# A change to a kernel

A Trainium2 kernel in raw Bass. Each change is traced through the code before it is run; then its result is given, and at the end why.

## The inputs

From the reference program:

~~~python
D_MODEL = 1024
BATCH = 1
SEQ = 256
DEPTH = 2
CHUNK = 64
N_META = 16
Q_BLOCK = 128
EPS = 1e-6
ROPE_THETA = 10000.0
RET_HEADS = 4
RET_QK_DIM = 128
RET_V_DIM = 128
RET_QK_W = RET_HEADS * RET_QK_DIM
RET_WIDTH = RET_HEADS * RET_V_DIM
MLA_HEADS = 4
MLA_NOPE = 128
MLA_ROPE = 64
MLA_V = 128
MLA_Q_RANK = 256
MLA_KV_RANK = 128
MLA_WIDTH = MLA_HEADS * MLA_V
MIX_WIDTH = RET_WIDTH + MLA_WIDTH
IN_SIZES = (RET_QK_W, RET_QK_W, RET_WIDTH, RET_WIDTH, MLA_Q_RANK, MLA_KV_RANK, MLA_ROPE)
D_IN = sum(IN_SIZES)
IN_SPLITS = tuple(int(s) for s in np.cumsum(IN_SIZES)[:-1])
D_FF = 3584
N_EXPERTS = 8
TOP_K = 2
N_DENSE = (DEPTH + 1) // 2
N_MOE = DEPTH // 2
kernel_name = "hybrid_retention_mla_moe_chunk_causal"
_drawn_inputs = setup_inputs
def setup_inputs(seed: int = 0) -> dict:
    key = jax.random.key(seed)
    ks = jax.random.split(key, 24)
    f32 = jnp.float32
    def nrm(k, shape, fan_in):
        return jax.random.normal(k, shape, f32) * (fan_in ** -0.5)
    def gain(k, shape):
        return 1.0 + 0.02 * jax.random.normal(k, shape, f32)
    return {
        "x": jax.random.normal(ks[0], (BATCH, SEQ, D_MODEL), f32),
        "meta_tokens": jax.random.normal(ks[1], (N_META, D_MODEL), f32),
        "attn_norm": gain(ks[2], (DEPTH, D_MODEL)),
        "w_in": nrm(ks[3], (DEPTH, D_MODEL, D_IN), D_MODEL),
        "q_norm": gain(ks[4], (DEPTH, MLA_Q_RANK)),
        "w_uq": nrm(ks[5], (DEPTH, MLA_Q_RANK, MLA_HEADS * (MLA_NOPE + MLA_ROPE)), MLA_Q_RANK),
        "kv_norm": gain(ks[6], (DEPTH, MLA_KV_RANK)),
        "w_ukv": nrm(ks[7], (DEPTH, MLA_KV_RANK, MLA_HEADS * (MLA_NOPE + MLA_V)), MLA_KV_RANK),
        "ret_out_gain": gain(ks[8], (DEPTH, RET_WIDTH)),
        "mla_out_gain": gain(ks[9], (DEPTH, MLA_WIDTH)),
        "w_out": nrm(ks[10], (DEPTH, MIX_WIDTH, D_MODEL), MIX_WIDTH),
        "ffn_norm": gain(ks[11], (DEPTH, D_MODEL)),
        "dense_w_gate": nrm(ks[12], (N_DENSE, D_MODEL, D_FF), D_MODEL),
        "dense_w_up": nrm(ks[13], (N_DENSE, D_MODEL, D_FF), D_MODEL),
        "dense_w_down": nrm(ks[14], (N_DENSE, D_FF, D_MODEL), D_FF),
        "router_w": nrm(ks[15], (N_MOE, D_MODEL, N_EXPERTS), D_MODEL),
        "moe_w_gate": nrm(ks[16], (N_MOE, N_EXPERTS, D_MODEL, D_FF), D_MODEL),
        "moe_w_up": nrm(ks[17], (N_MOE, N_EXPERTS, D_MODEL, D_FF), D_MODEL),
        "moe_w_down": nrm(ks[18], (N_MOE, N_EXPERTS, D_FF, D_MODEL), D_FF),
        "final_norm": gain(ks[19], (D_MODEL,)),
    }
def setup_inputs(seed=0):
    import zlib
    import numpy as np
    out = dict(_drawn_inputs(seed))
    spreads = {}
    factors = {'ret_out_gain': 4.641, 'final_norm': 8.163, 'q_norm': 3.572, 'ffn_norm': 3.396}
    for name, (base, spread) in spreads.items():
        noise = np.random.default_rng([zlib.crc32(name.encode()), seed]).standard_normal(out[name].shape)
        drawn = base * np.exp(spread * noise) if base else spread * noise
        out[name] = __import__('jax').numpy.asarray(drawn.astype(out[name].dtype))
    for name, factor in factors.items():
        out[name] = (out[name] * factor).astype(out[name].dtype)
    return out
~~~

## The kernel

This version passes the check below. Parts that the changes do not touch are left out, as marked.

~~~python
from contextlib import ExitStack
import numpy as np
import concourse.bass as bass
from concourse import mybir
F32 = mybir.dt.float32
F32R = mybir.dt.float32r
I32 = mybir.dt.int32
ALU = mybir.AluOpType
ACT = mybir.ActivationFunctionType
AX = mybir.AxisListType
P = 128
D = 1024
DK = D // P
META = 16
FRAMES = 256
L = META + FRAMES
CHUNK = 64
EPS = 1e-6
HEADS = 4
QR, KVR = 256, 128
ROPE = 64
SCALE = (P + ROPE) ** -0.5
DFF = 3584
EXPERTS = 8
CAP = 128
BIG = 1e30
SCRATCH = 13632
GAIN_AT = 10144
# ... lines 29 to 37 left out
CHUNKS = DFF // 256
FFN_UNITS = 3 * CHUNKS
# ... lines 40 to 44 left out
ROUNDS = FRAMES // CAP
PASSES = ROUNDS * EXPERTS
SLOT_COLS = PASSES + 1
# ... lines 48 to 50 left out
C_ID = 4 * L
C_TRI, C_IOTA = C_ID + P, C_ID + 2 * P
# ... lines 53 to 81 left out
SPLIT_OF = {}
# ... lines 83 to 86 left out
MOE_SPLIT = len(SPLIT_OF)
UNIT_OF = {v: k for k, v in SPLIT_OF.items()} | {MOE_SPLIT + n: MOE_AT + n for n in range(AHEAD)}
def build(nc, stream, h0, gains, router_w, fnorm, consts, out):
    with ExitStack() as ctx:
        def sb(name, shape, dt=F32):
            return ctx.enter_context(nc.sbuf_tensor(name, shape, dt))
        def sem(name):
            return ctx.enter_context(nc.semaphore(name))
# ... lines 95 to 99 left out
        sq3 = sq[:, :].rearrange("p (k t) -> p k t", k=8)
        scratch = sb("scratch", [P, SCRATCH])
        parts = sb("parts", [P, 24 * L], F32R)
        half_a, half_b, half_c = [
            [parts[:, a:a + 4 * L].rearrange("p (k t) -> p k t", k=4) for a in (at, at + 4 * L)] for at in (0, 8 * L, 16 * L)]
        ad = parts[:, 16 * L:24 * L].rearrange("p (b f t) -> p b f t", b=4, f=2)
        ad_hi, ad_lo = [ad[:, 0], ad[:, 1]], [ad[:, 2], ad[:, 3]]
        rows_in_halves = [(half_b, half_c), (half_b, half_a), (half_b, half_a)]
# ... lines 108 to 113 stand in the diff
        c_sb = sb("c_sb", [P, C_COLS])
        rw_sb = sb("rw_sb", [P, DK, EXPERTS])
        rw_gain = sb("rw_gain", [P, DK, EXPERTS])
        ones = sb("ones", [P, P])[:, :]
        warm = sb("warm", [P, 1])
        eps_sb = sb("eps_sb", [P, 1])
        nmx = sb("nmx", [P, HEADS, 3])
        sums = sb("sums", [P, HEADS, 3])
# ... lines 122 to 125 left out
        slot_gate = sb("slot_gate", [P, SLOT_COLS + 1, 1])
        tok_pair = sb("tok_pair", [P, 4, 2], I32)
        tok_slot = sb("tok_slot", [P, 4], I32)
        hn_rows = nc.dram_tensor("hn_rows", (FRAMES, D), F32).ap()
        acc_rows = nc.dram_tensor("acc_rows", (FRAMES + CAP, D), F32).ap()
        slot_rows = nc.dram_tensor("slot_rows", (P * SLOT_COLS, 2), I32).ap()
        at = [0]
        def carve(n):
            a = scratch[:, at[0]:at[0] + n]
            at[0] += n
            assert at[0] <= SCRATCH, at[0]
            return a
        def carve3(a, b):
            return carve(a * b).rearrange("p (a b) -> p a b", a=a)
        qT, kT, rg = carve3(HEADS, L), carve3(HEADS, L), carve3(HEADS, L)
        qn, kn = carve3(HEADS, L), carve3(HEADS, L)
        rv, vm = carve3(3, 512), carve3(3, 512)
        qpe, kpe, ckv, cq = carve3(2, L), carve(L), carve(L), carve3(2, L)
        raw = carve3(3, L)
        turned = rg[:, 0:3, :]
        rot = carve(L)
        std = carve3(HEADS, L)
        STx, STy = carve3(2, DECAY), carve3(2, L)
        at[0] = 0
        a_dense, sil_dense = carve3(2, L), carve3(2, L)
        at[0] = 0
        acc = carve3(2, D)
# ... lines 153 to 160 stand in the diff
        logit, sel, gate = carve3(2, EXPERTS), carve3(2, EXPERTS), carve3(2, EXPERTS)
        cmp_a, cmp_b = carve3(2 * EXPERTS, EXPERTS), carve3(2 * EXPERTS, EXPERTS)
        rank = carve3(2, EXPERTS)
# ... lines 164 to 170 stand in the diff
        gain_row = scratch[:, GAIN_AT:GAIN_AT + D]
        x_rows = scratch[:, GAIN_AT + D:GAIN_AT + 2 * D]
        place = scratch[:, GAIN_AT + 2 * D:GAIN_AT + 2 * D + 2 * EXPERTS].rearrange("p (t e) -> p t e", t=2)
        placed = scratch[:, GAIN_AT + 2 * D + 16:GAIN_AT + 2 * D + 32].rearrange("p (t e) -> p t e", t=2)
        slot_f = scratch[:, GAIN_AT + 2 * D + 32:GAIN_AT + 2 * D + 36].rearrange("p (t i) -> p t i", t=2)
        slot_up = scratch[:, GAIN_AT + 2 * D + 36:GAIN_AT + 2 * D + 40].rearrange("p (t i) -> p t i", t=2)
        fn_sb = scratch[:, GAIN_AT + 2 * D + 40:GAIN_AT + 3 * D + 40]
        bank = [ctx.enter_context(nc.psum_tensor(f"bank{i}", [P, 512], F32)) for i in range(8)]
        slot_in = [sem(f"slot_in{i}") for i in range(MOE_SLOTS)]
        direct_used, split_hi, split_lo, w_used = sem("direct_used"), sem("split_hi"), sem("split_lo"), sem("w_used")
        af_ready, mixf_ready, mix_hi = sem("af_ready"), sem("mixf_ready"), sem("mix_hi")
        first_in, first_hi, first_lo = sem("first_in"), sem("first_hi"), sem("first_lo")
        row_hi, row_ready, sq_summed, mla_read = sem("row_hi"), sem("row_ready"), sem("sq_summed"), sem("mla_read")
        eps_ready, mean_ready, mean_rooted = sem("eps_ready"), sem("mean_ready"), sem("mean_rooted")
        g_done, g_scaled, rg_scaled = sem("g_done"), sem("g_scaled"), sem("rg_scaled")
        a_hi_ready = sem("a_hi_ready")
        const_in, fn_in, out_stored = sem("const_in"), sem("fn_in"), sem("out_stored")
        x_in, gains_in, rw_in = [sem(f"x_in{q}") for q in range(4)], sem("gains_in"), sem("rw_in")
        round_shifted = sem("round_shifted")
        gain_in, rw_ready, tok_sum, tok_std, tokhn_ready = (
            sem("gain_in"), sem("rw_ready"), sem("tok_sum"), sem("tok_std"), sem("tokhn_ready"))
        pack_ready, tok_square = sem("pack_ready"), sem("tok_square")
        ones_set = sem("ones_set")
        sq_ready, ms_done, std_ready, h_added = sem("sq_ready"), sem("ms_done"), sem("std_ready"), sem("h_added")
        out_done, out_free = sem("out_done"), sem("out_free")
        rot_ready, rope_done = sem("rot_ready"), sem("rope_done")
        c_ready = sem("c_ready")
        sc_done, sc_free, p1_ready, exp_done, p2_ready = (
            sem("sc_done"), sem("sc_free"), sem("p1_ready"), sem("exp_done"), sem("p2_ready"))
        pt_done, pt_free, rs_done, decayed = sem("pt_done"), sem("pt_free"), sem("rs_done"), sem("decayed")
        silu_g, mix_ready, wo_done = sem("silu_g"), sem("mix_ready"), sem("wo_done")
        gu_done, silu_done, a_ready, d_done = sem("gu_done"), sem("silu_done"), sem("a_ready"), sem("d_done")
        link_sem = sem("vector_link")
        lg_done, sel_ready, pos_done = sem("lg_done"), sem("sel_ready"), sem("pos_done")
        gexp_in, gexp_out = sem("gexp_in"), sem("gexp_out")
        tok_done, tok_free = sem("tok_done"), sem("tok_free")
        rounds_ready = sem("rounds_ready")
        e_gu, e_silu, e_a = sem("e_gu"), sem("e_silu"), sem("e_a")
        e_af, at_done, e_ahi, e_xhi, y_zero = sem("e_af"), sem("at_done"), sem("e_ahi"), sem("e_xhi"), sem("y_zero")
        ye_ready, sc_out, acc_added = sem("ye_ready"), sem("sc_out"), sem("acc_added")
        gwt_done, gwt_ready, g_ready, gt_done, xg_ready = (
            sem("gwt_done"), sem("gwt_ready"), sem("g_ready"), sem("gt_done"), sem("xg_ready"))
        table_set, table_out, slot_ready, pair_ready, slot_out, table_in = (
            sem("table_set"), sem("table_out"), sem("slot_ready"), sem("pair_ready"), sem("slot_out"), sem("table_in"))
        gates_ready, hn_out, rows_in, rows_set = sem("gates_ready"), sem("hn_out"), sem("rows_in"), sem("rows_set")
# ... lines 216 to 221 stand in the diff
        def gain(c):
            return g_sb[:, c:c + 1]
        def slot(unit):
            return ring[:, unit % SLOTS, :]
        def moe_slot(m):
            s = m % MOE_SLOTS
            return ring[:, s, :] if s < SLOTS else hT[:, :, :].rearrange("p k t -> p (k t)")[:, 0:UNIT]
# ... lines 229 to 253 left out
        def _(sp):
            def load(n, cols=UNIT):
                if n >= SLOTS:
                    old = n - SLOTS
                    if is_direct(old):
                        sp.wait_ge(direct_used, DIRECT_OF[old] + 1)
                    else:
                        sp.wait_ge(split_lo, SPLIT_OF[old] + 1)
                sp.dma_start(ring[:, n % SLOTS, 0:cols], stream[n, :, 0:cols]).then_inc(slot_in[n % SLOTS], 16)
            sp.dma_start(g_sb[:, :], gains).then_inc(gains_in, 16)
            def load_rows(q):
                sp.dma_start(hT[:, 2 * q:2 * q + 2, :], h0[:, 2 * q:2 * q + 2, :]).then_inc(x_in[q], 16)
            def load_half(j):
                c = slice(j * UNIT // 2, (j + 1) * UNIT // 2)
                sp.dma_start(ring[:, 0, c], stream[0, :, c]).then_inc(slot_in[0] if j else first_in, 16)
# ... lines 269 to 275 left out
            sp.dma_start(c_sb[:, :], consts).then_inc(const_in, 16)
            load(2)
            sp.dma_start(rw_sb[:, :, :], router_w).then_inc(rw_in, 16)
            for n in range(3, MOE_AT):
                b = n - ATTN1_AT if n >= ATTN1_AT else n
                load(n, used_cols.get(b, UNIT) if b < ATTN_UNITS else UNIT)
                if n == ATTN1_AT + U_T2:
                    sp.wait_ge(rope_done, 2 * N_ROPES)
                    sp.dma_start(gain_row, fnorm[:, 1, :]).then_inc(gain_in, 16)
            def load_round(r):
                with sp.Fori(0, EXPERTS) as e:
                    it = r * EXPERTS + e
                    for m in range(FFN_UNITS):
                        if m == SLOTS:
                            sp.wait_ge(tok_free, 4)
                        before = SLOTS if 2 <= m < SLOTS else MOE_SLOTS
                        sp.wait_ge(split_lo, it * FFN_UNITS + (MOE_SPLIT + m - before + 1))
                        sp.dma_start(moe_slot(m), stream[e * FFN_UNITS + (MOE_AT + m), :, :]).then_inc(slot_in[m % MOE_SLOTS], 16)
            sp.wait_ge(direct_used, len(DIRECT_OF))
            load_round(0)
            sp.wait_ge(rounds_ready, 1)
            rounds = sp.value_load(rounds_sb[0:1, 0:1], min_val=1, max_val=2)
            with sp.If(rounds > 1):
                with sp.Fori(1, rounds) as r:
                    load_round(r)
            with sp.Else():
                sp.nop()
# ... lines 303 to 312 stand in the diff
            nc.gpsimd.memset(eps_sb[:], EPS).then_inc(ones_set, 1)
            nc.gpsimd.memset(nmx[:], 0.0).then_inc(ones_set, 1)
            nc.gpsimd.memset(sums[:], 1.0).then_inc(ones_set, 1)
            pool.wait_ge(gains_in, 16)
            pool.wait_ge(rw_in, 16)
            g = g_sb[:, G_FFN + DK:G_FFN + 2 * DK].unsqueeze(2).to_broadcast([P, DK, EXPERTS])
            nc.gpsimd.tensor_tensor(rw_gain[:, :, :], rw_sb[:, :, :], g, ALU.mult).then_inc(rw_ready, 1)
            nc.gpsimd.iota(slot_sb[:, :, 0:1], [[0, SLOT_COLS]], base=FRAMES, channel_multiplier=1).then_inc(table_set, 1)
# ... lines 321 to 323 left out
            nc.gpsimd.memset(slot_gate[:, 0:1, :], 0.0).then_inc(table_set, 1)
# ... lines 325 to 328 left out
            pool.dma_start(acc_rows[FRAMES:FRAMES + CAP, :], c_sb[:, 0:D]).then_inc(acc_out, 16)
# ... lines 330 to 332 left out
            pool.dma_start(fn_sb, fnorm[:, 0, :]).then_inc(fn_in, 16)
# ... lines 334 to 345 left out
            nc.gpsimd.tensor_copy(slot_gate[:, 1:SLOT_COLS + 1, :], slot_sb[:, :, 1:2].bitcast(F32)).then_inc(gates_ready, 1)
            pool.wait_ge(gates_ready, 1)
            pool.dma_start(acc_rows[0:FRAMES, :].rearrange("(t p) d -> p t d", t=2), acc[:, :, :]).then_inc(acc_out, 16)
            pool.wait_ge(rows_set, 1)
            pool.wait_ge(hn_out, 16)
            def rows_of(n):
                pool.indirect_dma_start(
                    out=x_rows, out_offset=None, in_=hn_rows,
                    in_offset=bass.IndirectOffsetOnAxis(ap=slot_sb[:, n, 0:1], axis=0),
                    bounds_check=FRAMES - 1, oob_is_err=False).then_inc(rows_in, 16)
            def add_rows(n):
                pool.indirect_dma_start(
                    out=acc_rows, out_offset=bass.IndirectOffsetOnAxis(ap=slot_sb[:, n, 0:1], axis=0),
                    in_=ye, in_offset=None, compute_op=ALU.add).then_inc(acc_out, 16)
            def passes(first):
                for n in range(first, first + EXPERTS):
                    pool.wait_ge(gt_done, 2 * n + 2)
                    rows_of(n + 1)
                    if n:
                        pool.wait_ge(ye_ready, n + 1)
                        add_rows(n - 1)
            def take_back(count):
                pool.wait_ge(acc_out, 32 + 16 * (count - 1))
                pool.dma_start(acc[:, :, :], acc_rows[0:FRAMES, :].rearrange("(t p) d -> p t d", t=2)).then_inc(acc_in, 16)
            passes(0)
            pool.wait_ge(rounds_ready, 1)
            rounds = pool.value_load(rounds_sb[0:1, 0:1], min_val=1, max_val=ROUNDS)
# ... lines 373 to 378 left out
        def _(pe):
# ... lines 380 to 386 left out
            def mm(dst, lhsT, rhs, start, stop, inc=None):
                return release(nc.tensor.matmul(dst, lhsT, rhs, start=start, stop=stop), inc)
            def turn(dst, src, inc=None):
                n = src.shape[0]
                return release(nc.tensor.transpose(dst, src, ident[0:n, 0:n]), inc)
# ... lines 392 to 395 left out
            def keep_clock(count, b=6):
                for _ in range(count):
                    mm(bank[b][:, 0:P], ones, ones, True, True)
# ... lines 399 to 627 left out
            def dense():
                def gate_up(c):
                    for j, kind in enumerate("gu"):
# ... lines 631 to 644 left out
                        used_up.append((w_used, 1))
                        if first:
                            square_sum(1)
                def down(c):
# ... lines 649 to 658 left out
                    used_up.append((w_used, 1))
# ... lines 660 to 664 left out
            def routing():
# ... lines 666 to 668 left out
                mm(b[:, 0:8], tri, sel[:, 0, :], True, True)
                mm(b[:, 8:16], ones, sel[:, 0, :], True, False)
                mm(b[:, 8:16], tri, sel[:, 1, :], False, True)
                mm(b[:, 16:24], ones, sel[:, 0, :], True, False)
                mm(b[:, 16:24], ones, sel[:, 1, :], False, True, pos_done)
            def gather_first():
                pe.wait_ge(tok_free, 4)
                pe.wait_ge(g_ready, 1)
                for d in range(DK):
                    if d % 4 == 0:
                        pe.wait_ge(tokhn_ready, 2 * (d // 4) + 2)
                    for t in range(2):
                        mm(bank[7 - d // 4][:, (d % 4) * CAP:(d % 4 + 1) * CAP], hn_tok[:, t, d * P:(d + 1) * P],
                           G[:, t, :], t == 0, t == 1, gt_done if d % 4 == 3 and t == 1 else None)
            def turn_rows(it):
                pe.wait_ge(rows_in, it * 16 + 16)
# ... lines 685 to 700 stand in the diff
                    pe.wait_ge(split_lo, it * FFN_UNITS + (m + 1))
                    return w_hi[:, m % HSLOTS, :], w_lo[:, m % HSLOTS, :]
                def into(kind, c):
                    dst = bank[(0 if kind == "g" else 2) + c % 2]
                    for i in range(2):
                        w = [x.rearrange("p (k c) -> p k c", k=4) for x in ready((kind, c, i))]
                        for kk in range(4):
# ... lines 708 to 711 left out
                        used_up.append((w_used, 1))
                def turn_hidden(c):
                    pe.wait_ge(e_af, it * MOE_CHUNKS + c + 1)
                    for f in range(4):
                        turn(bank[6 if c < MOE_CHUNKS - 1 else 3][:, f * CAP:(f + 1) * CAP], a_moe[:, f * P:(f + 1) * P],
                             at_done if f == 3 else None)
                def down(c):
                    for i in range(2):
# ... lines 720 to 725 left out
                        for ff in range(2):
                            f = 2 * i + ff
                            a = [x[c % 2][:, f * CAP:(f + 1) * CAP] for x in (ae_hi, ae_lo)]
                            for half in range(2):
                                end = c == MOE_CHUNKS - 1 and f == 3
                                mm3(bank[4 + half][:, :], a, [x[:, ff, half * 512:(half + 1) * 512] for x in w],
                                    c == 0 and f == 0, end, w_used if end and half == 1 else None)
                        if not (c == MOE_CHUNKS - 1 and i == 1):
                            used_up.append((w_used, 1))
                pe.wait_ge(xg_ready, it + 1)
# ... lines 736 to 742 left out
                down(MOE_CHUNKS - 1)
                assert not used_up
            pe.wait_ge(ones_set, 4)
            keep_clock(24)
            attention(0)
            dense()
            attention(1)
# ... lines 750 to 761 stand in the diff
            def high(n):
                arrived(act, UNIT_OF[n])
                if n >= HSLOTS:
                    act.wait_ge(w_used, n - HSLOTS + 1)
                A(w_hi[:, n % HSLOTS, :], slot(UNIT_OF[n]), ACT.Copy).then_inc(split_hi, 1)
            def high_half(j):
                act.wait_ge(slot_in[0] if j else first_in, 16)
                c = slice(j * UNIT // 2, (j + 1) * UNIT // 2)
                A(w_hi[:, 0, c], ring[:, 0, c], ACT.Copy).then_inc(split_hi if j else first_hi, 1)
            def row_high(n, k):
# ... lines 772 to 777 left out
                A(row(n, k)[0], hT[:, k, :], ACT.Copy, scale=row_gain(n, k)).then_inc(row_hi, 1)
            def row_square(k):
                A(sq3[:, k, :], hT[:, k, :], ACT.Square).then_inc(sq_ready, 1)
            def row_root(n):
                act.wait_ge(ms_done, n + 1)
                A(std[:, 3, :], norm_bank(n)[:, 0:L], ACT.Sqrt, bias=eps_sb[:, 0:1], scale=1.0 / D).then_inc(std_ready, 1)
            def rows(n, late=(), mid=()):
# ... lines 785 to 797 left out
                A(warm[:, :], eps_sb[:, :], ACT.Sqrt)
            def attention(layer):
# ... lines 800 to 804 left out
                def keep(name, dst, rows=P, cols=L):
                    A(dst, src(name, rows, cols), ACT.Copy).then_inc(out_free, 1)
                def keep_square(name, dst, sq_dst):
                    s = src(name)
                    A(dst, s, ACT.Copy)
                    A(sq_dst, s, ACT.Square).then_inc(out_free, 1)
                def mean(name, dst, n):
                    A(dst, src(name), ACT.Copy, scale=1.0 / n).then_inc(out_free, 1)
                def root(name, dst, n):
                    A(dst, src(name), ACT.Sqrt, bias=eps_sb[:, 0:1], scale=1.0 / n).then_inc(out_free, 1)
                def keep_raw(name):
# ... lines 816 to 819 left out
                    half = ROPE // 2 if "pe" in name else P // 2
# ... lines 821 to 825 left out
                def exps(h):
                    act.wait_ge(p1_ready, HEADS * layer + h + 1)
                    p = p_of(h)
                    for t, (rows, c0, c1) in enumerate([(P, 0, META + P), (P, META + P, MASK), (META, MASK, MASK + META)]):
                        x = A(p[0:rows, c0:c1], p[0:rows, c0:c1], ACT.Exp, bias=nmx[0:rows, h, t:t + 1], scale=SCALE,
                              accum_out=sums[0:rows, h, t:t + 1])
                    x.then_inc(exp_done, 1)
                def tables(h):
# ... lines 834 to 836 left out
                    A(STy[0:META, h % 2, :], y[0:META, 0:L], ACT.Copy).then_inc(pt_free, 1)
# ... lines 838 to 842 left out
                A(std[:, 2, :], std[:, 3, :], ACT.Square, scale=EPS ** 0.5).then_inc(eps_ready, 1)
# ... lines 844 to 850 left out
                for name in ROPES[2:9]:
                    keep_raw(name)
                    if name == "q1":
                        act.wait_ge(mean_ready, layer + 1)
                        A(std[:, 0:2, :], std[:, 0:2, :], ACT.Sqrt).then_inc(mean_rooted, 1)
# ... lines 856 to 876 left out
                for name in OUTS[OUTS.index("g0"):]:
# ... lines 878 to 897 left out
                    elif name == "bM3":
                        act.wait_ge(mixf_ready, 5 * layer + 1)
                        A(mla_parts[layer][0], qn[:, :, :], ACT.Copy).then_inc(mix_hi, 1)
# ... lines 901 to 904 left out
                for h in range(HEADS):
                    act.wait_ge(mixf_ready, 5 * layer + 2 + h)
                    A(ret_parts[layer][0][:, h, :], qT[:, h, :], ACT.Copy).then_inc(mix_hi, 1)
            def dense():
                for m, (kind, c) in enumerate(FFN_ORDER):
                    n = SPLIT_OF[DENSE_AT] + m + HSLOTS
                    if kind == "u":
                        act.wait_ge(af_ready, c + 1)
                        A(ad_hi[c % 2], a_dense, ACT.Copy).then_inc(a_hi_ready, 1)
# ... lines 914 to 918 left out
            def turn_copies():
                def copy(n):
                    part, t = n // 2, n % 2
                    A(acc[:, t, part * 512:(part + 1) * 512], bank[4 + n][:, :], ACT.Copy).then_inc(tok_free, 1)
                def square(n):
                    part, t = n // 2, n % 2
                    act.wait_ge(tok_done, n + 1)
                    A(sq[:, n * 512:(n + 1) * 512], bank[4 + n][:, :], ACT.Square,
                      accum_out=dev_tok[:, t, part:part + 1]).then_inc(tok_square, 1)
# ... lines 928 to 934 left out
                A(dev_tok[:, :, 2:3], dev_tok[:, :, 2:3], ACT.Sqrt, bias=eps_sb[:, 0:1], scale=1.0 / D).then_inc(tok_std, 1)
                copy(2)
                copy(3)
            def scatter_copy(it):
                act.wait_ge(w_used, it * FFN_UNITS + MOE_SPLIT)
                act.wait_ge(acc_out, it * 16 + 16)
                A(ye[:, 0:512], bank[4][:, :], ACT.Copy, scale=slot_gate[:, it, :])
                A(ye[:, 512:1024], bank[5][:, :], ACT.Copy, scale=slot_gate[:, it, :]).then_inc(ye_ready, 1)
            def take(n):
                for j in range(2):
                    act.wait_ge(gt_done, n * 2 + j + 1)
                    A(x_hi[:, 4 * j:4 * j + 4, :], bank[7 - j][:, :].rearrange("p (a b) -> p a b", a=4), ACT.Copy).then_inc(e_xhi, 1)
            def expert(it):
                def high_of(m):
                    n = MOE_SPLIT + m
                    act.wait_ge(slot_in[m % MOE_SLOTS], it * (16 * FFN_UNITS // MOE_SLOTS) + moe_arrivals(m))
                    act.wait_ge(w_used, it * FFN_UNITS + (n - HSLOTS + 1))
                    A(w_hi[:, n % HSLOTS, :], moe_slot(m), ACT.Copy).then_inc(split_hi, 1)
                def hidden(c):
                    act.wait_ge(at_done, it * MOE_CHUNKS + c + 1)
                    A(ae_hi[c % 2], bank[6 if c < MOE_CHUNKS - 1 else 3][:, :], ACT.Copy).then_inc(e_ahi, 1)
# ... lines 956 to 970 left out
            A(warm[:, :], eps_sb[:, :], ACT.Sqrt)
# ... lines 972 to 990 left out
            high(MOE_SPLIT - 1)
            for n in range(AHEAD):
                high(MOE_SPLIT + n)
            turn_copies()
            act.wait_ge(gexp_in, 1)
            A(v12[:, :, 2:3], v12[:, :, 2:3], ACT.Exp).then_inc(gexp_out, 1)
            A(warm[:, :], eps_sb[:, :], ACT.Silu)
            take(0)
            act.wait_ge(y_zero, 1)
            act.wait_ge(rounds_ready, 1)
            rounds = act.value_load(rounds_sb[0:1, 0:1], min_val=1, max_val=2)
            with act.Fori(0, rounds) as r:
# ... lines 1003 to 1015 stand in the diff
            chain = [0]
            def link(ins, inc=None):
                if inc is not None:
                    ins.then_inc(inc, 1)
                    dve.wait_ge(inc, 1)
                    return
                chain[0] += 1
                ins.then_inc(link_sem, 1)
                dve.wait_ge(link_sem, chain[0])
            def low(n):
                dve.wait_ge(split_hi, n + 1)
                V.tensor_tensor(w_lo[:, n % HSLOTS, :], slot(UNIT_OF[n]), w_hi[:, n % HSLOTS, :].bitcast(F32),
                                ALU.subtract).then_inc(split_lo, 1)
            def low_half(j):
                dve.wait_ge(split_hi if j else first_hi, 1)
                c = slice(j * UNIT // 2, (j + 1) * UNIT // 2)
                V.tensor_tensor(w_lo[:, 0, c], ring[:, 0, c], w_hi[:, 0, c].bitcast(F32),
                                ALU.subtract).then_inc(split_lo if j else first_lo, 1)
            def row_low(n, k):
                dve.wait_ge(row_hi, n * DK + k + 1)
                high_part, low_part = row(n, k)
                V.scalar_tensor_tensor(out=low_part, in0=hT[:, k, :], scalar=row_gain(n, k), in1=high_part.bitcast(F32),
                                       op0=ALU.mult, op1=ALU.subtract).then_inc(row_ready, 1)
            def sum_squares(n):
                dve.wait_ge(sq_ready, n * DK + DK)
                link(V.tensor_tensor(sq3[:, 0:4, :], sq3[:, 0:4, :], sq3[:, 4:8, :], ALU.add))
                link(V.tensor_tensor(sq3[:, 2:4, :], sq3[:, 0:2, :], sq3[:, 2:4, :], ALU.add))
                V.tensor_tensor(sq3[:, 3, :], sq3[:, 2, :], sq3[:, 3, :], ALU.add).then_inc(sq_summed, 1)
            def row_scale(n):
                dve.wait_ge(std_ready, n + 1)
                link(V.reciprocal(r_row[:, :], std[:, 3, :]))
            def attention(layer):
                u0 = base_of(layer)
                b = SPLIT_OF[u0]
                def rope(r):
# ... lines 1051 to 1059 left out
                    V.tensor_tensor(dst, raw[:, r % 3, :], cos, ALU.mult).then_inc(link_sem, 1)
# ... lines 1061 to 1063 left out
                    V.tensor_tensor(rot, turned[:, r % 3, :], sin, ALU.mult).then_inc(rot_ready, 1)
                    dve.wait_ge(link_sem, chain[0])
                    dve.wait_ge(rot_ready, layer * N_ROPES + r + 1)
                    if name == "kpe":
                        link(V.tensor_tensor(dst, dst, rot, ALU.add))
                        V.tensor_tensor(dst, dst, r_row[:, :], ALU.mult).then_inc(rope_done, 1)
                    else:
                        V.tensor_tensor(dst, dst, rot, ALU.add).then_inc(rope_done, 1)
                def latent_norm():
                    dve.wait_ge(mean_rooted, layer + 1)
                    link(V.reciprocal(std[:, 0:2, :], std[:, 0:2, :]))
                    for x, g, s in [(ckv, G_KV + layer, 0), (cq[:, 0, :], G_Q + 2 * layer, 1), (cq[:, 1, :], G_Q + 2 * layer + 1, 1)]:
                        V.scalar_tensor_tensor(out=x, in0=x, scalar=gain(g), in1=std[:, s, :],
                                               op0=ALU.mult, op1=ALU.mult).then_inc(c_ready, 1)
                def mask_max(h):
# ... lines 1079 to 1086 left out
                    V.tensor_scalar(nmx[:, h, :], nmx[:, h, :], -SCALE, None, ALU.mult).then_inc(p1_ready, 1)
# ... lines 1088 to 1094 left out
                def decay(h):
# ... lines 1096 to 1099 left out
                    V.tensor_tensor(STy[0:META, s, :], bank[5 + 2 * s][0:META, 0:L], t2[0:META, h * L:(h + 1) * L],
                                    ALU.mult).then_inc(decayed, 1)
                def rest(j):
# ... lines 1103 to 1107 left out
                    V.tensor_tensor(dst, full, high_part.bitcast(F32), ALU.subtract).then_inc(mix_ready, 1)
# ... lines 1109 to 1118 left out
                V.tensor_tensor(std[:, 0:2, :], std[:, 0:2, :], std[:, 2:3, :].to_broadcast([P, 2, L]), ALU.add).then_inc(mean_ready, 1)
# ... lines 1120 to 1150 left out
                V.reciprocal(sq3[:, 0, :], sq3[:, 0, :]).then_inc(pack_ready, 1)
# ... lines 1152 to 1154 left out
                V.tensor_tensor(rg[:, 0:3, :], rg[:, 0:3, :], r_row[:, :].unsqueeze(1).to_broadcast([P, 3, L]),
                                ALU.mult).then_inc(rg_scaled, 1)
# ... lines 1157 to 1164 left out
                V.tensor_tensor(rg[:, 3, :], rg[:, 3, :], r_row[:, :], ALU.mult).then_inc(rg_scaled, 1)
                dve.wait_ge(out_free, o_("sR", layer) + 1)
                V.reciprocal(sq3[:, 2, :], sq3[:, 2, :]).then_inc(pack_ready, 1)
# ... lines 1168 to 1174 left out
                for h in range(HEADS):
                    dve.wait_ge(out_free, o_(f"bR{h}", layer) + 1)
                    V.tensor_tensor(qT[:, h, :], qT[:, h, :], std[:, h, :], ALU.mult).then_inc(mixf_ready, 1)
# ... lines 1178 to 1181 left out
                for d in range(DK):
# ... lines 1183 to 1186 left out
                    V.tensor_tensor(hT[:, d, p0:L], hT[:, d, p0:L], bank[(d + 4) % 8][:, p0:L], ALU.add).then_inc(h_added, 1)
# ... lines 1188 to 1198 left out
            def dense():
                def add(c, ds):
                    for d in ds:
# ... lines 1202 to 1204 left out
                        V.tensor_tensor(hT[:, d, :], hT[:, d, :], bank[4 + d % 4][:, 0:L], ALU.add).then_inc(h_added, 1)
                for m, (kind, c) in enumerate(FFN_ORDER):
                    n = SPLIT_OF[DENSE_AT] + m + HSLOTS
                    if kind == "g":
                        dve.wait_ge(g_done, c + 1)
                        V.tensor_tensor(sil_dense[:, 0, :], bank[0][:, 0:L], r_row[:, :], ALU.mult)
                        V.tensor_tensor(sil_dense[:, 1, :], bank[1][:, 0:L], r_row[:, :], ALU.mult).then_inc(g_scaled, 1)
                    if kind == "u":
# ... lines 1213 to 1218 left out
                        V.tensor_tensor(a_dense[:, 1, :], bank[3][:, 0:L], sil_dense[:, 1, :], ALU.mult).then_inc(af_ready, 1)
# ... lines 1220 to 1222 left out
                        V.tensor_tensor(ad_lo[c % 2], a_dense, ad_hi[c % 2].bitcast(F32), ALU.subtract).then_inc(a_ready, 1)
# ... lines 1224 to 1227 left out
                for d in range(DK):
                    add(CHUNKS - 1, (d,))
# ... lines 1230 to 1232 left out
            def routing():
                E = EXPERTS
# ... lines 1235 to 1237 left out
                link(x)
                la = logit.unsqueeze(2).to_broadcast([P, 2, E, E])
                lb = logit.unsqueeze(3).to_broadcast([P, 2, E, E])
                low = col(C_LOW, E * E).rearrange("p (a b) -> p a b", a=E).unsqueeze(1).to_broadcast([P, 2, E, E])
                ca, cb = [x.rearrange("p (t a) b -> p t a b", t=2) for x in (cmp_a, cmp_b)]
                V.tensor_tensor(ca, la, lb, ALU.is_gt)
                link(V.tensor_tensor(cb, la, lb, ALU.is_equal))
                link(V.tensor_tensor(cb, cb, low, ALU.mult))
                link(V.tensor_tensor(ca, ca, cb, ALU.add))
                link(V.tensor_reduce(rank, ca, axis=AX.X, op=ALU.add))
                link(V.tensor_scalar(sel, rank, 2.0, None, ALU.is_lt), sel_ready)
                V.tensor_scalar(far, sel, -4096.0, 4096.0, ALU.mult, ALU.add)
                V.tensor_scalar(oh1, rank, 0.0, None, ALU.is_equal)
                link(V.tensor_scalar(oh2, rank, 1.0, None, ALU.is_equal))
                dve.wait_ge(tok_square, 4)
                V.tensor_tensor(dev_tok[:, :, 2:3], dev_tok[:, :, 0:1], dev_tok[:, :, 1:2], ALU.add).then_inc(tok_sum, 1)
                dve.wait_ge(pos_done, 1)
                for t in range(2):
                    x = V.tensor_tensor(route[:, 0:E, t], far[:, t, :], bank[2][:, t * E:(t + 1) * E], ALU.add)
                link(x)
                for t in range(2):
                    x = V.tensor_scalar(G[:, t, :], col(C_IOTA, CAP), route[:, 0, t:t + 1], None, ALU.is_equal)
                x.then_inc(g_ready, 1)
                dve.wait_ge(tok_std, 1)
                link(V.reciprocal(dev_tok[:, :, 3:4], dev_tok[:, :, 2:3]))
                dve.wait_ge(gain_in, 16)
                for half in range(2):
                    dve.wait_ge(tok_free, 2 * half + 2)
                    for t in range(2):
                        s = slice(half * 512, (half + 1) * 512)
# ... lines 1268 to 1273 stand in the diff
                    link(V.tensor_reduce(v12[:, :, i:i + 1], gate, axis=AX.X, op=ALU.add))
                link(V.tensor_tensor(v12[:, :, 2:3], v12[:, :, 1:2], v12[:, :, 0:1], ALU.subtract))
# ... lines 1276 to 1281 stand in the diff
                for i, oh in ((0, oh1), (1, oh2)):
                    link(V.tensor_tensor(placed, oh, place, ALU.mult))
                    link(V.tensor_reduce(slot_f[:, :, i:i + 1], placed, axis=AX.X, op=ALU.add))
                link(V.tensor_scalar(slot_up, slot_f, float(CAP * SLOT_COLS), float(EXPERTS - CAP * SLOT_COLS), ALU.is_ge, ALU.mult))
                V.tensor_tensor(tok_slot[:, :].rearrange("p (t i) -> p t i", t=2), slot_f, slot_up, ALU.add).then_inc(slot_ready, 1)
                dve.wait_ge(gexp_out, 1)
                link(V.tensor_scalar(v12[:, :, 3:4], v12[:, :, 2:3], 1.0, None, ALU.add))
                link(V.reciprocal(v12[:, :, 3:4], v12[:, :, 3:4]))
                link(V.tensor_tensor(v12[:, :, 2:3], v12[:, :, 2:3], v12[:, :, 3:4], ALU.mult))
                pair_gate = tok_pair[:, :, 1:2].bitcast(F32).rearrange("p (t i) n -> p t i n", t=2)
                V.tensor_copy(pair_gate[:, :, 0, :], v12[:, :, 3:4])
                V.tensor_copy(pair_gate[:, :, 1, :], v12[:, :, 2:3]).then_inc(pair_ready, 1)
            def take(n):
                for j in range(2):
                    dve.wait_ge(e_xhi, n * 2 + j + 1)
                    d = slice(4 * j, 4 * j + 4)
                    x = V.tensor_tensor(x_lo[:, d, :], bank[7 - j][:, :].rearrange("p (a b) -> p a b", a=4),
                                        x_hi[:, d, :].bitcast(F32), ALU.subtract)
# ... lines 1300 to 1306 stand in the diff
                def low_of(m):
                    n = MOE_SPLIT + m
                    dve.wait_ge(split_hi, it * FFN_UNITS + (n + 1))
                    V.tensor_tensor(w_lo[:, n % HSLOTS, :], moe_slot(m), w_hi[:, n % HSLOTS, :].bitcast(F32),
                                    ALU.subtract).then_inc(split_lo, 1)
                def hidden(c):
                    dve.wait_ge(e_ahi, it * MOE_CHUNKS + c + 1)
                    V.tensor_tensor(ae_lo[c % 2], bank[6 if c < MOE_CHUNKS - 1 else 3][:, :], ae_hi[c % 2].bitcast(F32),
                                    ALU.subtract).then_inc(e_a, 1)
                low_of(AHEAD)
                for m, (kind, c, i) in enumerate(MOE_ORDER[:-1]):
                    if (kind, i) == ("u", 1):
                        dve.wait_ge(e_silu, it * MOE_CHUNKS + c + 1)
                        V.tensor_tensor(a_moe, bank[2 + c % 2][:, :], sil_moe, ALU.mult).then_inc(e_af, 1)
# ... lines 1321 to 1328 left out
            link(V.memset(rot, 0.0))
# ... lines 1330 to 1343 left out
            sum_squares(2)
            low(SPLIT_OF[ATTN1_AT] + 2)
            attention(1)
            routing()
            dve.wait_ge(rounds_ready, 1)
            rounds = dve.value_load(rounds_sb[0:1, 0:1], min_val=1, max_val=2)
            with dve.Fori(0, rounds) as r:
                with dve.Fori(0, EXPERTS) as e:
# ... lines 1352 to 1371 stand in the diff
    pos = np.arange(L, dtype=f)
    def angles(dim):
        inv = f(10000.0) ** (-np.arange(0, dim, 2, dtype=f) / f(dim))
        ang = (pos[:, None] * inv[None, :]).astype(f)
        return np.cos(ang).astype(f).T, np.sin(ang).astype(f).T
    c = np.zeros((P, C_COLS), f)
    cos, sin = angles(P)
    c[:, C_COS:C_COS + L], c[:, C_SIN:C_SIN + L] = np.tile(cos, (2, 1)), np.concatenate([-sin, sin])
# ... lines 1380 to 1383 left out
    c[:, C_IOTA:C_IOTA + CAP] = np.arange(CAP)
    c[:, C_LOW:C_PACK] = np.tril(np.ones((EXPERTS, EXPERTS)), -1).ravel()
# ... lines 1386 to 1462 left out
~~~

## The check

Each version is built for the chip and then run in the instruction-level simulator with its race detector on. The run must end, and the outputs must be finite and agree with the reference within bounds. A version can fail by a data race, a semaphore race, a deadlock, NaN or inf, wrong values, a read of memory that it has not written, or a refusal by the build. The simulator fills memory that was never written with NaN and refuses most reads of bytes that still belong to an earlier tile. The race detector takes semaphore waits and drains, with what follows from them, as order. Queue order serves between TensorE's matmuls and transposes, except in the row-tile case below; on another engine it does not order a compute instruction's write after an earlier compute instruction's read, whatever the distance. It also counts as data races, when nothing orders them, two engines on one PSUM bank and 32-partition quadrant, reads included; two matmuls from different row tiles of one tiling mode into one bank and quadrant; and two Pool instructions in which different Q7 cores both read or both write the same 16 partitions, the cores being counted from each operand's start partition. A wait on an engine's compute instruction covers its earlier compute instructions. Most reads of SBUF or PSUM bytes last written under another tensor's name are refused, padding included.

## Change 1, to the kernel above

~~~diff
--- before.py
+++ after.py
@@ -108,6 +108,8 @@
         mla_parts, ret_parts = [half_a, half_c], [half_c, half_a]
         x_hi = parts[:, 0:DK * CAP].rearrange("p (k c) -> p k c", k=DK)
         x_lo = parts[:, DK * CAP:2 * DK * CAP].rearrange("p (k c) -> p k c", k=DK)
+        y_hi, y_lo = [parts[:, a * D:(a + 1) * D] for a in (4, 5)]
+        into_tokens = parts[:, 6 * D:6 * D + FRAMES]
         ae = parts[:, 2 * DK * CAP:4 * DK * CAP].rearrange("p (b n) -> p b n", b=4)
         ae_hi, ae_lo = [ae[:, 0, :], ae[:, 1, :]], [ae[:, 2, :], ae[:, 3, :]]
         g_sb = sb("g_sb", [P, G_COLS])
@@ -153,8 +155,8 @@
         hn_tok = carve3(2, D)
         sil_moe, a_moe = carve(512), carve(512)
         ye = carve(D)
-        G = carve3(2, CAP)
-        GWT = carve(FRAMES)
+        G, G_last = carve3(2, CAP), carve3(2, CAP)
+        graded = carve(512)
         route = carve3(EXPERTS, 2)
         nxt = carve(2)
         far = carve3(2, EXPERTS)
@@ -164,7 +166,7 @@
         oh1, oh2 = carve3(2, EXPERTS), carve3(2, EXPERTS)
         v12 = carve3(2, 4)
         cnt = carve(4)
-        fin = carve3(2, 2)
+        fin = carve3(2, 4)
         res = carve3(2, D)
         dev_tok = carve3(2, 4)
         assert at[0] <= GAIN_AT
@@ -216,6 +218,8 @@
         acc_out, acc_in = sem("acc_out"), sem("acc_in")
         e_link = sem("expert_link")
         fsq, fstd, res_ready = sem("final_squares"), sem("final_std"), sem("res_ready")
+        y_hi_ready, y_lo_ready, fin_eps, fin_scale = sem("y_hi_ready"), sem("y_lo_ready"), sem("fin_eps"), sem("fin_scale")
+        graded_ready, last_half = sem("graded_ready"), sem("last_half")
         def col(c, n=P):
             return c_sb[:, c:c + n]
         ident, tri = col(C_ID), col(C_TRI)
@@ -303,10 +307,13 @@
             for m in range(AHEAD):
                 sp.wait_ge(split_lo, rounds * (EXPERTS * FFN_UNITS) + (MOE_SPLIT + m - MOE_SLOTS + 1))
                 sp.dma_start(moe_slot(m), stream[MOE_AT + m, :, :]).then_inc(slot_in[m % MOE_SLOTS], 16)
-            for j in range(2):
-                sp.wait_ge(res_ready, j + 1)
-                sp.dma_start(out[j * P:(j + 1) * P, :], res[:, j, :]).then_inc(out_stored, 16)
-            sp.wait_ge(out_stored, 32)
+            sp.wait_ge(res_ready, 1)
+            sp.dma_start(out[0:P, :], res[:, 0, :]).then_inc(out_stored, 16)
+            sp.wait_ge(res_ready, 2)
+            sp.dma_start(out[P:2 * P, 0:512], res[:, 1, 0:512]).then_inc(out_stored, 16)
+            sp.wait_ge(last_half, 1)
+            sp.dma_start(out[P:2 * P, 512:D], res[:, 1, 512:D]).then_inc(out_stored, 16)
+            sp.wait_ge(out_stored, 48)
         @block.gpsimd
         def _(pool):
             nc.gpsimd.memset(ones, 1.0).then_inc(ones_set, 1)
@@ -685,16 +692,21 @@
                 for d in range(DK):
                     turn(bank[7 - d // 4][:, (d % 4) * CAP:(d % 4 + 1) * CAP], x_rows[:, d * P:(d + 1) * P],
                          gt_done if d % 4 == 3 else None)
-            def scatter_last(its):
-                pe.wait_ge(xg_ready, its + 1)
+            def turn_last():
                 pe.wait_ge(g_ready, 2)
                 for t in range(2):
-                    turn(bank[7][:, t * P:(t + 1) * P], G[:, t, :], gwt_done if t else None)
+                    turn(bank[3][:, t * P:(t + 1) * P], G_last[:, t, :], gwt_done if t else None)
                 pe.wait_ge(gwt_ready, 1)
-                pe.wait_ge(ye_ready, its + 1)
-                for j in range(4):
-                    t, half = j // 2, j % 2
-                    mm(bank[j][:, :], GWT[:, t * P:(t + 1) * P], ye[:, half * 512:(half + 1) * 512], True, True, sc_out)
+            def scatter_last():
+                keep_clock(4)
+                for half in range(2):
+                    c = slice(half * 512, (half + 1) * 512)
+                    pe.wait_ge(y_hi_ready, half + 1)
+                    for t in range(2):
+                        mm(bank[2 * half + t][:, :], into_tokens[:, t * P:(t + 1) * P], y_hi[:, c], True, False)
+                    pe.wait_ge(y_lo_ready, half + 1)
+                    for t in range(2):
+                        mm(bank[2 * half + t][:, :], into_tokens[:, t * P:(t + 1) * P], y_lo[:, c], False, True, sc_out)
             def expert(it):
                 def ready(key):
                     m = MOE_SPLIT + MOE_ORDER.index(key)
@@ -750,12 +762,13 @@
             routing()
             keep_clock(8, 3)
             gather_first()
+            turn_last()
             pe.wait_ge(rounds_ready, 1)
             rounds = pe.value_load(rounds_sb[0:1, 0:1], min_val=1, max_val=2)
             with pe.Fori(0, rounds) as r:
                 with pe.Fori(0, EXPERTS) as e:
                     expert(r * EXPERTS + e)
-            scatter_last(rounds * EXPERTS)
+            scatter_last()
         @block.scalar
         def _(act):
             A = nc.scalar.activation
@@ -1003,13 +1016,26 @@
                 with act.Fori(0, EXPERTS) as e:
                     expert(r * EXPERTS + e)
             its = rounds * EXPERTS
-            scatter_copy(its)
+            act.wait_ge(w_used, its * FFN_UNITS + MOE_SPLIT)
+            for half in range(2):
+                A(y_hi[:, half * 512:(half + 1) * 512], bank[4 + half][:, :], ACT.Copy,
+                  scale=slot_gate[:, its, :]).then_inc(y_hi_ready, 1)
             A(warm[:, :], eps_sb[:, :], ACT.Sqrt)
+            def square(n):
+                half, t = n // 2, n % 2
+                c = slice(half * 512, (half + 1) * 512)
+                act.wait_ge(acc_added, n + 1)
+                A(res[:, t, c], acc[:, t, c], ACT.Square, scale=D ** -0.5, accum_out=fin[:, t, half:half + 1]).then_inc(fsq, 1)
+            square(0)
+            square(1)
             for t in range(2):
-                act.wait_ge(acc_added, 2 * t + 2)
-                A(res[:, t, :], acc[:, t, :], ACT.Square, accum_out=fin[:, t, 0:1]).then_inc(fsq, 1)
-                act.wait_ge(fsq, t + 1)
-                A(fin[:, t, 1:2], fin[:, t, 0:1], ACT.Sqrt, bias=eps_sb[:, 0:1], scale=1.0 / D).then_inc(fstd, 1)
+                square(2 + t)
+                act.wait_ge(fsq, 3 + t)
+                act.wait_ge(fin_eps, t + 1)
+                A(fin[:, t, 3:4], fin[:, t, 1:2], ACT.Sqrt, bias=fin[:, t, 2:3]).then_inc(fstd, 1)
+            act.wait_ge(graded_ready, 1)
+            act.wait_ge(fin_scale, 2)
+            A(res[:, 1, 512:D], graded, ACT.Copy, scale=fin[:, 1, 3:4]).then_inc(last_half, 1)
         @block.vector
         def _(dve):
             V = nc.vector
@@ -1268,6 +1294,11 @@
                         V.scalar_tensor_tensor(out=hn_tok[:, t, s], in0=acc[:, t, s], scalar=dev_tok[:, t, 3:4],
                                                in1=gain_row[:, s], op0=ALU.mult, op1=ALU.mult).then_inc(tokhn_ready, 1)
                 link(V.tensor_reduce(cnt[:, 0:1], bank[2][:, 16:24], axis=AX.X, op=ALU.max))
+                link(V.tensor_scalar(cnt[:, 1:2], cnt[:, 0:1], float(CAP), -float(CAP), ALU.is_gt, ALU.mult))
+                link(V.tensor_scalar(nxt, route[:, EXPERTS - 1, :], cnt[:, 1:2], None, ALU.add))
+                for t in range(2):
+                    x = V.tensor_scalar(G_last[:, t, :], col(C_IOTA, CAP), nxt[:, t:t + 1], None, ALU.is_equal)
+                x.then_inc(g_ready, 1)
                 V.tensor_scalar(rounds_sb[:, 0:1], cnt[:, 0:1], float(CAP), 1.0, ALU.is_gt, ALU.add).then_inc(rounds_ready, 1)
                 for i, oh in ((0, oh1), (1, oh2)):
                     link(V.tensor_tensor(gate, oh, logit, ALU.mult))
@@ -1276,6 +1307,8 @@
                 V.tensor_tensor(v12[:, :, 2:3], v12[:, :, 2:3], dev_tok[:, :, 3:4], ALU.mult).then_inc(gexp_in, 1)
                 link(V.memset(bank[4][:, :], 0.0))
                 V.memset(bank[5][:, :], 0.0).then_inc(y_zero, 1)
+                dve.wait_ge(gwt_done, 1)
+                V.tensor_copy(into_tokens, bank[3][:, 0:FRAMES]).then_inc(gwt_ready, 1)
                 take(0)
                 link(V.scalar_tensor_tensor(out=place, in0=route[:, 0:E, 0:2].rearrange("p e t -> p t e"), scalar=float(SLOT_COLS),
                                        in1=col(C_IOTA, E).unsqueeze(1).to_broadcast([P, 2, E]), op0=ALU.mult, op1=ALU.add))
@@ -1300,7 +1333,7 @@
                 x.then_inc(xg_ready, 1)
             def add_out(j):
                 dve.wait_ge(sc_out, j + 1)
-                t, half = j // 2, j % 2
+                half, t = j // 2, j % 2
                 a = acc[:, t, half * 512:(half + 1) * 512]
                 V.tensor_tensor(a, a, bank[j][:, :], ALU.add).then_inc(acc_added, 1)
             def expert(it):
@@ -1352,20 +1385,27 @@
                     expert(r * EXPERTS + e)
                 V.tensor_scalar(route[:, :, 0:2], route[:, :, 0:2], -float(CAP), None, ALU.add).then_inc(round_shifted, 1)
                 dve.wait_ge(round_shifted, r + 1)
-            link(V.tensor_scalar(nxt, route[:, EXPERTS - 1, :], float(CAP), None, ALU.add))
-            for t in range(2):
-                x = V.tensor_scalar(G[:, t, :], col(C_IOTA, CAP), nxt[:, t:t + 1], None, ALU.is_equal)
-            x.then_inc(g_ready, 1)
-            dve.wait_ge(gwt_done, 1)
-            V.tensor_copy(GWT, bank[7][:, 0:FRAMES]).then_inc(gwt_ready, 1)
+            its = rounds * EXPERTS
+            for half in range(2):
+                c = slice(half * 512, (half + 1) * 512)
+                dve.wait_ge(y_hi_ready, half + 1)
+                V.scalar_tensor_tensor(out=y_lo[:, c], in0=bank[4 + half][:, :], scalar=slot_gate[:, its, :],
+                                       in1=y_hi[:, c].bitcast(F32), op0=ALU.mult, op1=ALU.subtract).then_inc(y_lo_ready, 1)
             dve.wait_ge(acc_in, 16)
-            for j in range(4):
-                add_out(j)
             dve.wait_ge(fn_in, 16)
+            add_out(0)
+            add_out(1)
+            dve.wait_ge(fsq, 2)
+            V.tensor_scalar(fin[:, :, 2:3], fin[:, :, 0:1], EPS, None, ALU.add).then_inc(fin_eps, 2)
+            add_out(2)
+            add_out(3)
+            V.tensor_tensor(graded, acc[:, 1, 512:D], fn_sb[:, 512:D], ALU.mult).then_inc(graded_ready, 1)
             for t in range(2):
                 dve.wait_ge(fstd, t + 1)
-                link(V.reciprocal(fin[:, t, 1:2], fin[:, t, 1:2]))
-                V.scalar_tensor_tensor(out=res[:, t, :], in0=acc[:, t, :], scalar=fin[:, t, 1:2], in1=fn_sb[:, :],
+                V.reciprocal(fin[:, t, 3:4], fin[:, t, 3:4]).then_inc(fin_scale, 1)
+                dve.wait_ge(fin_scale, t + 1)
+                c = slice(0, 512 if t else D)
+                V.scalar_tensor_tensor(out=res[:, t, c], in0=acc[:, t, c], scalar=fin[:, t, 3:4], in1=fn_sb[:, c],
                                        op0=ALU.mult, op1=ALU.mult).then_inc(res_ready, 1)
 def _tables():
     f = np.float32
~~~

### Trace

1. Hunks in order.
 - `parts` views: `y_hi`, `y_lo`, `into_tokens` at columns 4096, 5120, 6144.
 - Scratch: `GWT` (256) goes; `G_last` (256) and `graded` (512) come; `fin` grows from 4 to 8 columns.
 - Semaphores: `y_hi_ready`, `y_lo_ready`, `fin_eps`, `fin_scale`, `graded_ready`, `last_half`.
 - SP: three output stores, total 48.
 - PE: `turn_last` (bank 3) before the loop; `scatter_last` becomes hi/lo matmuls into banks 0 to 3 with `keep_clock(4)`.
 - ACT tail: writes `y_hi`, squares by half, roots, and the last half of `res`.
 - DVE routing: `cnt[:, 1:2]`, `nxt`, `G_last`, then `into_tokens` from bank 3.
 - DVE `add_out` index swap; DVE tail rewritten.

2. Does the new space fit? `parts` has 24*272 = 6528 columns and `into_tokens` ends at 6400. `ae` ends at 4096, so `y_hi` starts exactly after it.
 Scratch after `at[0] = 0`: 2048 + 2048 + 1024 + 1024 = 6144; G pair 6656; `graded` 7168; `route` 7184; `nxt` 7186; `far` 7202; three small ones 7250; compares 7506; `rank` 7522; one-hots 7554; `v12` 7562; `cnt` 7566; `fin` 7574; `res` 9622; `dev_tok` 9630. The assert against 10144 holds.

3. Is the earlier `G_last` numerically the same? Before, `route` had lost 128 per round and `nxt` added 128, giving route - 128*(rounds-1). Now `cnt[:, 1:2]` is (count > 128) * -128, added to the unshifted `route`. One round gives route and two rounds give route - 128. Equal. Each of `cnt`, `nxt` passes through `link` before its reader.

4. Can `turn_last` deadlock? PE waits `g_ready` 2. DVE raises it after the `tokhn_ready` work and before `dve.wait_ge(gwt_done, 1)`, and needs nothing from `turn_last` until then. PE then waits `gwt_ready` 1, which DVE raises right after its copy out of bank 3. ACT's `gexp_in` and `take(0)` depend on DVE and `gather_first` only. No cycle. The wait on `gwt_ready` also keeps PE's expert writes off bank 3 until the copy ends.
 `into_tokens` lies in `half_c`, last read by PE in attention(1). DVE later consumes PE results built after those reads, so that closes as far as the printed lines go.

5. Are `y_hi` and `y_lo` ordered? ACT waits `w_used`, reads bank 4 then 5, and raises `y_hi_ready` per half. DVE waits half+1 and reads the same bank, so ACT and DVE meet on different banks only. DVE has one PSUM input there, which is legal. PE waits `y_hi_ready` and `y_lo_ready` for each half; stationary and moving operands are both F32R. Four groups sit in four banks, each with its own start and stop, so no bits are cleared across groups.
 The gate read at `slot_gate[:, its, :]` has its >= 8. ACT passed `acc_out` >= 32 in earlier `scatter_copy` calls, and the pool issued that DMA after `gates_ready`; DVE inherits this through `y_hi_ready`.

6. Which waits left with old `scatter_last`? `pe.wait_ge(xg_ready, its + 1)` and `pe.wait_ge(ye_ready, its + 1)`. The second is replaced by `y_hi_ready`. The first said that `take(its)` had finished with banks 7 and 6: the pool fetches rows n+1 for the last pass too, and `turn_rows` writes both. New `keep_clock(4)` writes bank 6 by default (`b=6`) with no wait printed before it. ACT and DVE read bank 6 in `take` through `bank[7 - j]`, j = 1. Whether a later wait in `expert` (`e_a` of the last chunk) covers that depends on the order in `expert`, which is left out. Possible collision, not certain.

7. The `add_out` swap: j = 0..3 maps to (half, t) = (0,0), (0,1), (1,0), (1,1), and PE writes bank 2*half+t = j. `sc_out` rises in that same order. Values agree.

8. The ACT tail: `square(n)` waits `acc_added` n+1 and writes `fin[:, t, half]` as a mean square through scale D**-0.5. DVE waits `fsq` 2, adds EPS to column 0 into column 2, and raises `fin_eps` by 2; ACT waits 1 and then 2. The amount 2 is unlike the other engine increments in the printed lines, and the Trainium skill's overview speaks of compute semaphores rising by 1; whether the build enforces this cannot be seen. The root uses column 1 plus bias column 2, after `fsq` 3+t and `fin_eps`. Both fins are ordered. DVE's reciprocal waits `fstd`, and `fin_scale` is waited before each use.

9. The stores: `res[:, 1, 0:512]` waits `res_ready` 2, `res[:, 1, 512:D]` waits `last_half`, total 3*16 = 48. DVE overwrites `res[:, t, ...]` after `fstd`, which ACT raises after its squares into the same bytes. ACT's own overwrite of `res[:, 1, 512:D]` follows its `fsq` 4 wait. Good.

10. The DVE neighbours of `graded`:
 `add_out(3)` is `V.tensor_tensor(a, a, bank[j][:, :], ALU.add).then_inc(acc_added, 1)` with half = 1, t = 1, so it writes `acc[:, 1, 512:1024]`.
 The next DVE instruction is `V.tensor_tensor(graded, acc[:, 1, 512:D], fn_sb[:, 512:D], ALU.mult)`. It reads exactly those 512 columns.
 Does any wait stand between? The last DVE wait is `dve.wait_ge(sc_out, 4)`, inside `add_out(3)` itself and before its write. `dve.wait_ge(fsq, 2)` covers adds 0 and 1 only. No `link` and no wait on `acc_added` 4 follows. The first wait that would cover it is `dve.wait_ge(fin_scale, 1)`, after `graded`.
 Could queue order serve? The Trainium skill's VectorE page says the pipeline drain does not make a same-engine read after write safe: a copy of a tile's tail just written saw the last columns stale. No instruction intervenes here. The checker gives queue order to TensorE's matmuls and transposes, except in the row-tile case, and DVE order must come from waits or explicit drains. The old tail read `acc` only after `fstd`, which ACT raised after `acc_added`.
 So this is an unordered read after write on `acc`, on every schedule.

11. Weighing: the `graded` read against `add_out(3)` is certain. The bank 6 write by `keep_clock(4)` without the `xg_ready` wait is a second possible race and of the same kind. The increment by 2 is a small chance of a build refusal. Nothing points to wrong values or a deadlock. Forecast: the race detector stops at a data race, most firmly on `acc[:, 1, 512:D]` between two adjacent vector instructions.

Verdict before the run: it fails with a data race (chance of passing: 7 in 100).

### Result

The version failed with a data race.

~~~text
PsumBankConflict: PSUM bank conflict (core 0): PE WRITE(bank6) and the earlier DVE READ(bank6) both use PSUM bank 6, partitions 0-31, and nothing orders them: the earlier instruction is DVE instruction #1058 and engine PE is only synchronized with DVE instructions through #1056.
Prior Instruction I-8811 : DVE TensorTensor wait:S[e_xhi]>=R[DVE_tmp_8808] out=[dt.float32r@parts_set+1536:[[6528, 128], [1, 512]]] in=[dt.float32@bank6_set:[[512, 128], [1, 512]], dt.float32@parts_set+512:[[6528, 128], [1, 512]]] op=AluOpType.subtract  update:S[xg_ready]++1
Current Instruction I-6209 :  PE Matmult out=[dt.float32@bank6_set:[[512, 128], [1, 128]]] in=[dt.float32@ones_set:[[128, 128], [1, 128]], dt.float32@ones_set:[[128, 128], [1, 128]]] start_tensor_calc=True stop_tensor_calc=True tile_size=(128, 128) tile_position=(0, 0) 
~~~

## Trying a fix

Step 6 found this: `keep_clock(4)` writes bank 6 while DVE #1058, the `take` subtract raising `xg_ready`, may still read it; PE has synchronised only through #1056. The repair restores the `xg_ready` wait and also closes step 10's unordered `acc` read with `acc_added` 4.

~~~diff
--- before.py
+++ after.py
@@ -698,5 +698,6 @@
                     turn(bank[3][:, t * P:(t + 1) * P], G_last[:, t, :], gwt_done if t else None)
                 pe.wait_ge(gwt_ready, 1)
-            def scatter_last():
+            def scatter_last(its):
+                pe.wait_ge(xg_ready, its + 1)
                 keep_clock(4)
                 for half in range(2):
@@ -769,5 +770,5 @@
                 with pe.Fori(0, EXPERTS) as e:
                     expert(r * EXPERTS + e)
-            scatter_last()
+            scatter_last(rounds * EXPERTS)
         @block.scalar
         def _(act):
@@ -1400,4 +1401,5 @@
             add_out(2)
             add_out(3)
+            dve.wait_ge(acc_added, 4)
             V.tensor_tensor(graded, acc[:, 1, 512:D], fn_sb[:, 512:D], ALU.mult).then_inc(graded_ready, 1)
             for t in range(2):
~~~

The `xg_ready` count is one per `take`, so `its + 1` covers the last DVE reads of bank 6, and the ACT reads through `e_xhi`. The four `add_out` calls raise `acc_added` to exactly 4 before `graded`. Both increments come from work that needs nothing behind the new waits, so a deadlock is unlikely. The remaining risk is a later fault in the new tail or in reused scratch that the early stop hid. Chance of passing: 87 in 100.

The patched version passed the check.

The run found no fault left with both waits in place; nothing was run on a chip. The call of `take` inside each pass stands in left-out lines; the old code's wait for the same count, `its + 1`, supports the count that the patch uses. The patch cures the bank 6 fault and keeps the change. Its price is that the four warming matmuls can no longer overlap the last `take`. Sending them to another bank, as `keep_clock(8, 3)` does, is another place to mend, if that bank's last readers are covered. That the check would also have stopped at the `acc` read is inferred.

## Why change 1 failed

The rule is the check's own: two engines on one PSUM bank and quadrant, reads included, must be ordered. The Trainium skill's PSUM page gives the same for the chip, where an overlap raises `PSUM_COLLISION` and the colliding reader mostly gets wrong data. Before the change, `scatter_last` wrote no bank 6 and opened with the `xg_ready` wait, which stood before all of its PE writes.

The trace in hindsight. The forecast of a data race was right, but its leading place was not the reported one: step 11 expected the stop "most firmly on `acc[:, 1, 512:D]`", and the message names the pair of step 6. Step 6 left it "Possible collision, not certain", because the order inside `expert` is left out; the message settles that nothing orders the pair.

Step 10's read of `acc` just after `add_out(3)` was never reported, since the run stopped earlier. By the VectorE page it is a real hazard, and the patched version removes it with `dve.wait_ge(acc_added, 4)`. Step 8's doubt about the increment by 2 is settled for the build: the patched version keeps it and passes. The space totals of step 2, 9630 scratch columns and 6400 in `parts`, hold.

To carry over. When a change drops a wait such as `xg_ready` and adds dummy matmuls, check which other engines last read or write the bank they write by default and which remaining waits cover those accesses.
